# A change to a kernel

A Trainium2 kernel in raw Bass. Each change is traced through the code before it is run; then its result is given, and at the end why.

## The inputs

From the reference program:

~~~python
D_MODEL = 1024
BATCH = 1
SEQ = 256
DEPTH = 1
D_MIX = D_MODEL
GLA_HEADS = 4
GLA_HEAD_V = (D_MIX // 2) // GLA_HEADS
GLA_HEAD_K = GLA_HEAD_V // 2
GLA_GATE_RANK = 16
GLA_GATE_TAU = 16.0
GLA_CHUNK = 64
MOBA_HEADS = 4
MOBA_HEAD_DIM = (D_MIX - GLA_HEADS * GLA_HEAD_V) // MOBA_HEADS
MOBA_BLOCK = 256
MOBA_TOPK = 3
MOBA_QUERY_GROUP = 8
ROPE_THETA = 10000.0
D_FF = -(-8 * D_MODEL // (3 * 256)) * 256
EPS = 1e-6
GLA_QK = GLA_HEADS * GLA_HEAD_K
GLA_V = GLA_HEADS * GLA_HEAD_V
MOBA_W = MOBA_HEADS * MOBA_HEAD_DIM
IN_SIZES = (GLA_QK, GLA_QK, GLA_V, GLA_V, GLA_GATE_RANK, MOBA_W, MOBA_W, MOBA_W)
IN_OFFSETS = tuple(int(o) for o in np.cumsum((0,) + IN_SIZES))
D_IN_PROJ = IN_OFFSETS[-1]
kernel_name = "hymba_gla_moba_hybrid_block"
_drawn_inputs = setup_inputs
def setup_inputs(seed: int = 0) -> dict:
    key = jax.random.key(seed)
    ks = jax.random.split(key, 16)
    f32 = jnp.float32
    nrm = lambda k, shape, fan: jax.random.normal(k, shape, f32) * (fan ** -0.5)
    gain = lambda k, shape: 1.0 + 0.02 * jax.random.normal(k, shape, f32)
    x = jax.random.normal(ks[0], (BATCH, SEQ, D_MODEL), f32)
    offsets = jax.random.randint(ks[1], (BATCH, 1), 0, 1024, dtype=jnp.int32)
    positions = (offsets + jnp.arange(SEQ, dtype=jnp.int32)[None, :]).astype(jnp.int32)
    return {
        "x": x,
        "positions": positions,
        "norm1_gain": gain(ks[2], (DEPTH, D_MODEL)),
        "w_in": nrm(ks[3], (DEPTH, D_MODEL, D_IN_PROJ), D_MODEL),
        "w_gate_up": nrm(ks[4], (DEPTH, GLA_GATE_RANK, GLA_QK), GLA_GATE_RANK),
        "b_gate": 0.1 * jax.random.normal(ks[5], (DEPTH, GLA_QK), f32),
        "gla_out_gain": gain(ks[6], (DEPTH, GLA_HEAD_V)),
        "moba_out_gain": gain(ks[7], (DEPTH, MOBA_HEAD_DIM)),
        "w_out": nrm(ks[8], (DEPTH, D_MIX, D_MODEL), D_MIX),
        "norm2_gain": gain(ks[9], (DEPTH, D_MODEL)),
        "w_ffn_gate": nrm(ks[10], (DEPTH, D_MODEL, D_FF), D_MODEL),
        "w_ffn_up": nrm(ks[11], (DEPTH, D_MODEL, D_FF), D_MODEL),
        "w_ffn_down": nrm(ks[12], (DEPTH, D_FF, D_MODEL), D_FF),
        "final_norm_gain": gain(ks[13], (D_MODEL,)),
    }
def setup_inputs(seed=0):
    import zlib
    import numpy as np
    out = dict(_drawn_inputs(seed))
    spreads = {}
    factors = {'b_gate': 3.565,
     'gla_out_gain': 7.518,
     'moba_out_gain': 4.533,
     'norm2_gain': 4.757,
     'final_norm_gain': 2.75}
    for name, (base, spread) in spreads.items():
        noise = np.random.default_rng([zlib.crc32(name.encode()), seed]).standard_normal(out[name].shape)
        drawn = base * np.exp(spread * noise) if base else spread * noise
        out[name] = __import__('jax').numpy.asarray(drawn.astype(out[name].dtype))
    for name, factor in factors.items():
        out[name] = (out[name] * factor).astype(out[name].dtype)
    return out
~~~

## The kernel

This version passes the check below. Parts that the changes do not touch are left out, as marked.

~~~python
from contextlib import ExitStack
import numpy as np
import concourse.bass as bass
from concourse import mybir
P = 128
SEQ, D = 256, 1024
T = SEQ // P
KC = D // P
HEADS = 4
DV = 128
DK = 64
PAIRS = HEADS // 2
MID = P // 2
RANK = 16
TAU = 16.0
QK = HEADS * DK
W = HEADS * DV
HALF = DV // 2
D_FF = 2816
EPS = 1e-6
ROPE_THETA = 10000.0
GQK, GV, GR, LOW, MQ, MK, MV = np.cumsum([0, 2 * QK, W, W, RANK, W, W]).tolist()
BLOCKS = (GQK, MQ, MK, MV, GV, GR)
FF = 256
PHASES = D_FF // FF
UNIT = 2048
RAW, RING = 3, 6
IN_UNITS, OUT_UNITS = 2 * len(BLOCKS), 4
EARLY = 2
PHASE0 = IN_UNITS + OUT_UNITS
UNITS = PHASE0 + 3 * PHASES
LOOPED = (PHASES - 3) // 2
LOW_COPIES = [P, KC, P // (2 * RANK), RANK]
SCALE = float(DV) ** -0.5
GATE_UP_BANKS = ((0, 3), (2, 1))
SQUARE = 32
QUADS = 4
X2T_BANKS = (0, 3, 1, 2)
X3_PARTS = ((0, 0, 512), (0, 512, 1024), (1, 0, 512), (1, 512, 768), (1, 768, 1024))
LAST_BANKS = (2, 0)
ROOT_D = float(D) ** -0.5
OUT1_DVE = ((0, 384), (384, 704))
OUT1_ACT = (704, 1024)
MASKED = -3.0e38
PI_BELOW = float(np.nextafter(np.float32(np.pi), np.float32(0)))
MAGIC = 1.5 * 2.0 ** 23
NORM1_ROW, NORM2_ROW, GLA_ROW, MOBA_ROW, GAIN_ROWS = 0, KC, 2 * KC, 2 * KC + 1, 2 * KC + 2
TWO_PI_BITS, TWO_PI_SCALE = 0x6487ED5110B4611A62633145C, 96
def two_pi_parts(n):
    rest, parts = TWO_PI_BITS, []
    for _ in range(n):
        grain = 1 << max(rest.bit_length() - 12, 0)
        part = rest // grain * grain
        parts.append(float(part) / 2.0 ** TWO_PI_SCALE)
        rest -= part
    return parts
def phase_unit(j):
    return PHASE0 + 3 * j - (1 if j else 0)
def fill(u):
    return u // RAW + (1 if u % RAW >= EARLY else 0)
def build_block(nc, x, positions, norm1_gain, w_in, w_gate_up, b_gate, gla_out_gain, moba_out_gain,
                w_out, norm2_gain, w_ffn_gate, w_ffn_up, w_ffn_down, final_norm_gain, inv_freq, out):
    f32, f32r, i32 = mybir.dt.float32, mybir.dt.float32r, mybir.dt.int32
    ALU = mybir.AluOpType
    ACT = mybir.ActivationFunctionType
    AX = mybir.AxisListType
    with ExitStack() as ctx:
        def sb(name, shape, dt=f32):
            return ctx.enter_context(nc.sbuf_tensor(name, [P, *shape], dt))
        def sem(name):
            return ctx.enter_context(nc.semaphore(name))
        acc = ctx.enter_context(nc.psum_tensor("acc", [P, 4, 512], f32))
        aux = ctx.enter_context(nc.psum_tensor("aux", [P, 4, 512], f32))
# ... lines 74 to 76 left out
        x_sb = sb("x_sb", [T, D])
        aT_hi = sb("aT_hi", [KC, SEQ], f32r)
        aT_lo = sb("aT_lo", [KC, SEQ], f32r)
# ... lines 80 to 90 left out
        gains = sb("gains", [GAIN_ROWS])
# ... lines 92 to 116 left out
        reuse_b = sb("reuse_b", [1024])
        reuse_c = sb("reuse_c", [1536])
        reuse_d = sb("reuse_d", [1024])
# ... lines 120 to 145 left out
        hiddenT = reuse_c[:, 1024:1536]
        hidden = reuse_c[:, 512:1024].rearrange("p (t n) -> p t n", t=T)
        out_sb = reuse_e[:, :].rearrange("p (t n) -> p t n", t=T)
        m_raw = reuse_d[:, :].rearrange("p (t h d) -> p t h d", t=T, h=HEADS)
        o_moba = m_raw
        m_flat = reuse_d[:, :].rearrange("p (t n) -> p t n", t=T)
        m_rot = reuse_e[:, :].rearrange("p (w t h d) -> p w t h d", w=2, t=T, h=HEADS)
        s_0 = reuse_e[:, 0:512].rearrange("p (h k) -> p h k", h=HEADS)
        s_1 = reuse_e[:, 512:1536].rearrange("p (h k) -> p h k", h=HEADS)
        mT = reuse_f[:, :].rearrange("p (w h s) -> p w h s", w=2, h=HEADS)
        probT = reuse_f[:, 0:1536].rearrange("p (b h q) -> p b h q", b=3, h=HEADS)
        silu_r = reuse_f[:, 0:1024].rearrange("p (t h v) -> p t h v", t=T, h=HEADS)
        ang, turns, turns_lo, sin_arg = (reuse_e[:, n * T * HALF:(n + 1) * T * HALF] for n in range(4))
        x_loaded = [sem(f"x_loaded_{t}") for t in range(T)]
        rows_loaded = sem("rows_loaded")
        norm1_loaded = sem("norm1_loaded")
        low_loaded = sem("low_loaded")
        bias_loaded = sem("bias_loaded")
        first_loaded = [sem(f"first_loaded_{n}") for n in range(4 * EARLY)]
        warm_built = sem("warm_built")
        row0_hi_ready = sem("row0_hi_ready")
        up_zeroed = sem("up_zeroed")
        up_loaded = sem("up_loaded")
        pos_loaded = sem("pos_loaded")
        freq_loaded = sem("freq_loaded")
# ... lines 171 to 228 left out
        moba_in_psum = sem("moba_in_psum")
        update_in_psum = sem("update_in_psum")
        states_ready = sem("states_ready")
        gla_in_psum = sem("gla_in_psum")
        sq_ready = sem("sq_ready")
        silu_r_ready = sem("silu_r_ready")
        heads_ready = sem("heads_ready")
        headsT_in_psum = sem("headsT_in_psum")
        headsT_hi_ready = sem("headsT_hi_ready")
        headsT_lo_ready = sem("headsT_lo_ready")
        mixed_in_psum = sem("mixed_in_psum")
        x2_ready = sem("x2_ready")
        x2T_in_psum = sem("x2T_in_psum")
        x2T_hi_ready = sem("x2T_hi_ready")
        x2T_lo_ready = sem("x2T_lo_ready")
        gu_in_psum = sem("gu_in_psum")
        silu_ready = sem("silu_ready")
        hidden_ready = sem("hidden_ready")
        hiddenT_built = sem("hiddenT_built")
        hiddenT_in_psum = sem("hiddenT_in_psum")
        hiddenT_hi_ready = sem("hiddenT_hi_ready")
        hiddenT_lo_ready = sem("hiddenT_lo_ready")
        down_in_psum = sem("down_in_psum")
        x3_ready = sem("x3_ready")
        x3_sums_ready = sem("x3_sums_ready")
# ... lines 254 to 264 left out
        def _(sp):
            def load_first(n):
                sp.dma_start(raw[:, n // 4, (n % 4) * 512:(n % 4 + 1) * 512],
                             w_in[0, n * P:(n + 1) * P, BLOCKS[0]:BLOCKS[0] + 512]).then_inc(first_loaded[n], 16)
            for t in range(T):
                sp.dma_start(x_sb[:, t, :], x[0, t * P:(t + 1) * P, :]).then_inc(x_loaded[t], 16)
            for n in range(KC):
                load_first(n)
            def load_unit(slot, parts):
                for dst, src in parts:
                    sp.dma_start(dst, src).then_inc(raw_loaded[slot], 16)
            def rows_unit(slot, w, row, n_rows, col, width):
                buf = raw[:, slot, :].rearrange("p (k n) -> p k n", k=n_rows)
                half = n_rows // 2
                load_unit(slot, [(buf[:, h * half:(h + 1) * half, :],
                                  w[row + h * half * P:row + (h + 1) * half * P, col:col + width]
                                  .rearrange("(k p) n -> p k n", p=P)) for h in range(2)])
            def gate_up_unit(slot, j, h):
                buf = raw[:, slot, :].rearrange("p (k w n) -> p k w n", k=4, w=2)
                rows = slice(4 * P * h, 4 * P * (h + 1))
                load_unit(slot, [(buf[:, :, g, :], w[0, rows, bass.ds(j * FF, FF)].rearrange("(k p) n -> p k n", p=P))
                                 for g, w in enumerate((w_ffn_gate, w_ffn_up))])
            def down_unit(slot, j):
                buf = raw[:, slot, :].rearrange("p (k n) -> p k n", k=2)
                load_unit(slot, [(buf[:, k, :], w_ffn_down[0, bass.ds(j * FF + k * P, P), :]) for k in range(2)])
            def raw_free(u):
                if isinstance(u, int) and u < RAW + EARLY:
                    sp.wait_ge(first_lo_ready, 4 * (u - RAW + 1))
                else:
                    sp.wait_ge(lo_ready, u - RAW - EARLY + 1)
# ... lines 295 to 297 left out
            for row, n_rows, src in ((NORM2_ROW, KC, norm2_gain.rearrange("l (k p) -> (l k) p", p=P)),
                                     (GLA_ROW, 1, gla_out_gain), (MOBA_ROW, 1, moba_out_gain)):
                sp.dma_start(other_rows[row - KC:row - KC + n_rows, :], src).then_inc(rows_loaded, 16)
            sp.wait_ge(up_zeroed, 1)
            for n in range(2):
# ... lines 303 to 311 left out
            def ffn_units(j, u, slot, with_down=True):
                for h in range(2):
                    raw_free(u + h)
                    gate_up_unit((slot + h) % RAW, j, h)
                if with_down:
                    raw_free(u + 2)
                    down_unit((slot + 2) % RAW, j - 1)
            ffn_units(0, PHASE0, PHASE0, with_down=False)
            ffn_units(1, phase_unit(1), phase_unit(1))
            sp.wait_ge(x2_ready, 2 * T)
            sp.dma_start(gain_f, final_norm_gain.unsqueeze(0).to_broadcast([P, D])).then_inc(gain_f_loaded, 16)
            with sp.Fori(0, LOOPED) as i:
# ... lines 324 to 334 left out
        def _(pool):
            n_seq = [0]
            def then(ins):
                n_seq[0] += 1
                ins.then_inc(pool_seq, 1)
                pool.wait_ge(pool_seq, n_seq[0])
# ... lines 341 to 369 left out
            def wide_rstd(norm, t):
                pool.wait_ge(ss_ready, norm * T + t + 1)
                then(nc.gpsimd.tensor_scalar(ms[:, norm, t:t + 1], ss[:, norm, t:t + 1], 1.0 / D, EPS, ALU.mult, ALU.add))
                nc.gpsimd.tensor_tensor(rstd[:, norm, t:t + 1], ms[:, norm, t:t + 1], minus_half[:, 0:1],
                                        ALU.pow).then_inc(rstd_ready, 1)
# ... lines 375 to 379 left out
            pool.wait_ge(cum_in_psum, 1)
            nc.gpsimd.memset(reuse_b[:, :], 0.0).then_inc(a_zeroed, 1)
            for group in range(2):
                pool.wait_ge(ms_h_ready, group + 1)
# ... lines 384 to 400 left out
        def _(pe):
            def product(dst, k, t, right_hi, right_lo, first, last, left_hi=aT_hi, left_lo=aT_lo):
                tok = slice(t * P, (t + 1) * P)
                nc.tensor.matmul(dst, left_hi[:, k, tok], right_hi, start=first, stop=False)
                nc.tensor.matmul(dst, left_hi[:, k, tok], right_lo, start=False, stop=False)
                return nc.tensor.matmul(dst, left_lo[:, k, tok], right_hi, start=False, stop=last)
            def unit_ready(u):
                pe.wait_ge(hi_ready, u - EARLY + 1)
                pe.wait_ge(lo_ready, u - EARLY + 1)
            def weights(slot, width, k, lo=0, hi=None):
                hi = width if hi is None else hi
                return (w_hi[:, slot, k * width + lo:k * width + hi], w_lo[:, slot, k * width + lo:k * width + hi])
            def warm_up(n):
                for _ in range(n):
                    nc.tensor.matmul(acc[:, 2, 0:SEQ], warm[:, 0:P], warm, start=True, stop=True)
# ... lines 416 to 418 left out
            def x_transposed(t, banks):
                for bank in banks:
                    for k in (2 * bank, 2 * bank + 1):
                        last = nc.tensor.transpose(aux[:, bank, (k % 2) * SEQ + t * P:(k % 2) * SEQ + (t + 1) * P],
                                                   x_sb[:, t, k * P:(k + 1) * P], ident[:, :])
                    if t == T - 1:
                        last.then_inc(xT_in_psum, 1)
# ... lines 426 to 440 left out
            def first_row(k):
                right_hi, right_lo = weights(k // 4, 512, k % 4)
                toks = [slice(t * P, (t + 1) * P) for t in range(T)]
                pe.wait_ge(xT_hi_ready, k + 1)
                pe.wait_ge(first_hi_ready, k) if k else pe.wait_ge(row0_hi_ready, 1)
                for t in range(T):
                    nc.tensor.matmul(acc[:, t, :], aT_hi[:, k, toks[t]], right_hi, start=k == 0, stop=False)
# ... lines 448 to 457 left out
            def other_gains():
                pe.wait_ge(gains_ready, 1)
                pe.wait_ge(rows_loaded, 48)
                nc.tensor.transpose(aux[:, 3, 0:GAIN_ROWS - KC], other_rows[0:GAIN_ROWS - KC, :],
                                    ident[0:GAIN_ROWS - KC, 0:GAIN_ROWS - KC]).then_inc(gains_in_psum, 1)
            def gate_low():
                pe.wait_ge(low_hi_ready, 1)
                pe.wait_ge(low_lo_ready, 1)
                pe.wait_ge(xT_hi_ready, KC)
                pe.wait_ge(xT_lo_ready, KC)
                for k in range(KC):
                    left = w_hi[:, RING - 1, k * P:(k + 1) * P]
                    nc.tensor.matmul(aux[:, 2, 0:SEQ], left, aT_hi[:, k, :], start=k == 0, stop=False)
                    last = nc.tensor.matmul(aux[:, 2, 0:SEQ], left, aT_lo[:, k, :], start=False, stop=k == KC - 1)
                last.then_inc(low_in_psum, 1)
# ... lines 473 to 487 left out
            def transposes(bank, blocks):
                for n, src in enumerate(blocks):
                    last = nc.tensor.transpose(aux[:, bank, n * P:(n + 1) * P], src, ident[:, :])
                return last
            def logits():
                pe.wait_ge(lowT_ready, 1)
                pe.wait_ge(up_loaded, 32)
                for t in range(T):
                    last = nc.tensor.matmul(aux[:, 1, t * QK:(t + 1) * QK], lowT[:, t * P:(t + 1) * P], w_up[:, :], start=True, stop=True)
                last.then_inc(logits_in_psum, 1)
            def cumulate():
                pe.wait_ge(log_a_ready, 1)
                pe.wait_ge(consts_built, 1)
                nc.tensor.matmul(aux[:, 2, :], tri_mid[:, :], log_hi, start=True, stop=False)
                nc.tensor.matmul(aux[:, 2, :], tri_mid[:, :], log_lo, start=False, stop=True)
                for t, tri in enumerate((tri_rest, tri_cum)):
                    cols = slice(t * QK, (t + 1) * QK)
                    nc.tensor.matmul(aux[:, 3, cols], tri[:, :], log_hi[:, cols], start=True, stop=False)
                    last = nc.tensor.matmul(aux[:, 3, cols], tri[:, :], log_lo[:, cols], start=False, stop=True)
                last.then_inc(cum_in_psum, 1)
            def gla_transposed():
                pe.wait_ge(gla_ops_ready, 3)
                for bank, src in ((1, q_mid), (2, k_mid)):
                    transposes(bank, [src[:, t, pair * P:(pair + 1) * P] for pair in range(PAIRS)
                                      for t in range(T)]).then_inc(glaT_in_psum, 1)
                transposes(0, [q_cum[:, pair * P:(pair + 1) * P] for pair in range(PAIRS)]).then_inc(glaT_in_psum, 1)
            def moba_transposed(which):
                pe.wait_ge(rotated, which + 1)
                if which == 0:
                    pe.wait_ge(glaT_by_act, 3)
                else:
                    pe.wait_ge(mT_by_act, 1)
                    pe.wait_ge(mT_by_dve, 1)
                for n, bank in enumerate((3, 0)):
                    transposes(bank, [m_rot[:, which, t, h, :] for h in (2 * n, 2 * n + 1)
                                      for t in range(T)]).then_inc(mT_in_psum, 1)
            def gla_scores():
                pe.wait_ge(glaT_by_act, 2)
                pe.wait_ge(glaT_by_dve, 1)
                for t in range(T):
                    tok = slice(t * P, (t + 1) * P)
                    for pair in range(PAIRS):
                        col = (t * PAIRS + pair) * P
                        for par in range(2):
                            rows = slice(par * DK, (par + 1) * DK)
                            last = nc.tensor.matmul(aux[:, 1 + par, col:col + P], kiT[rows, pair, tok],
                                                    qdT[rows, pair, par, tok], start=True, stop=True)
                last.then_inc(a_in_psum, 1)
# ... lines 536 to 548 left out
            def probs_transposed():
                pe.wait_ge(probs_ready, 2)
                for bank, (s, k) in enumerate(((s_0, 0), (s_1, 0), (s_1, P))):
                    transposes(bank, [s[:, h, k:k + P] for h in range(HEADS)]).then_inc(probT_in_psum, 1)
            def moba_outputs():
                pe.wait_ge(probT_by_act, 2)
                pe.wait_ge(probT_by_dve, 1)
                pe.wait_ge(block_ready, 8)
                for t, bank in ((0, 3), (1, 0)):
                    for h in range(HEADS):
                        for k in range(t + 1):
                            last = nc.tensor.matmul(aux[:, bank, h * DV:(h + 1) * DV], probT[:, t + k, h, :],
                                                    mv[:, k, h * DV:(h + 1) * DV], start=k == 0, stop=k == t)
                    last.then_inc(moba_in_psum, 1)
            def gla_updates():
                pe.wait_ge(block_ready, 10)
                pe.wait_ge(gla_ops_ready, 4)
                for pair in range(PAIRS):
                    for par in range(2):
                        h, rows = 2 * pair + par, slice(par * DK, (par + 1) * DK)
                        cols = slice(h * DV, (h + 1) * DV)
                        last = nc.tensor.matmul(aux[rows, 1, cols], k_end[:, h * DK:(h + 1) * DK], gv[:, 0, cols],
                                                start=True, stop=True)
                last.then_inc(update_in_psum, 1)
            def gla_outputs():
                pe.wait_ge(a_ready, 2)
                pe.wait_ge(states_ready, 2)
                for t in range(T):
                    for h in range(HEADS):
                        cols = slice(h * DV, (h + 1) * DV)
                        last = nc.tensor.matmul(aux[:, 1 + t, cols], a_gla[:, t, h, :], gv[:, t, cols],
                                                start=True, stop=t == 0)
                        if t:
                            last = nc.tensor.matmul(aux[:, 1 + t, cols], qcT[:, h // 2, :], state[:, h, :],
                                                    start=False, stop=True)
                    last.then_inc(gla_in_psum, 1)
            def heads_transposed(group, banks):
                for t, bank in enumerate(banks):
                    n = 2 * group + t
                    pe.wait_ge(heads_ready, n + 1)
                    o = (o_moba, o_gla)[group]
                    transposes(bank, [o[:, t, h, :] for h in range(HEADS)]).then_inc(headsT_in_psum, 1)
            def out_product(t, group, n):
                for k in range(4):
                    u = IN_UNITS + 2 * group + k // 2
                    last = product(acc[:, 2 * t + n, :], group * HEADS + k, t,
                                   *weights(u % RING, D, k % 2, 512 * n, 512 * n + 512),
                                   group == 0 and k == 0, group == 1 and k == 3)
                    if t == 1 and n == 1 and k % 2:
                        last.then_inc(unit_used, 1)
                if group == 1 and not (t == 1 and n == 1):
                    last.then_inc(mixed_in_psum, 1)
            def x2_transposed(part):
                t, n = part // 2, part % 2
                pe.wait_ge(x2_ready, part + 1)
                transposes(X2T_BANKS[part], [x_sb[:, t, k * P:(k + 1) * P]
                                             for k in range(4 * n, 4 * n + 4)]).then_inc(x2T_in_psum, 1)
            def gate_up(slot, h, t, parity, midway=None):
                for k in range(4):
                    last = product(aux[:, GATE_UP_BANKS[parity][t], :], 4 * h + k, t, *weights(slot, 512, k),
                                   h == 0 and k == 0, h == 1 and k == 3)
                    if k == 1 and midway is not None:
                        midway()
                if t == 1:
                    last.then_inc(unit_used, 1)
                elif h == 1:
                    last.then_inc(gu_in_psum, 1)
            def last_hidden_transposed():
                pe.wait_ge(hidden_ready, PHASES * 2)
                transposes(1, [hidden[:, t, k * P:(k + 1) * P] for k in range(2)
                               for t in range(T)]).then_inc(hiddenT_in_psum, 1)
            def down_part(slot, t, lo_col, hi_col, first=False, last=False, ks=(0, 1), stop=False):
                left = (aT_hi, aT_lo) if last else (pT_hi, pT_lo)
                n = lo_col // 512
                for k in ks:
                    ins = product(acc[:, 2 * t + n, lo_col - 512 * n:hi_col - 512 * n], k, t,
                                  *weights(slot, D, k, lo_col, hi_col), first and k == 0, (last or stop) and k == 1, *left)
                return ins
            def hiddenT_ready(j):
                pe.wait_ge(hiddenT_hi_ready, j)
                pe.wait_ge(hiddenT_lo_ready, j)
            def down(slot, j, first=False):
                hiddenT_ready(j)
                for t in range(T):
                    for n in range(2):
                        last = down_part(slot, t, 512 * n, 512 * n + 512, first)
                last.then_inc(unit_used, 1)
            def gate_up_phase(u, slot, parity):
                for h in range(2):
                    unit_ready(u + h)
                    for t in range(T):
                        gate_up((slot + h) % RING, h, t, parity)
            def ffn_phase(j, u, slot, parity, first=False):
                gate_up_phase(u, slot, parity)
                unit_ready(u + 2)
                down((slot + 2) % RING, j, first=first)
# ... lines 645 to 656 left out
            for t in range(T):
                pe.wait_ge(headsT_hi_ready, t + 1)
                pe.wait_ge(headsT_lo_ready, t + 1)
                pe.wait_ge(block_ready, 10) if t == 0 else pe.wait_ge(silu_r_ready, 2)
                for n in range(2):
                    if t == 0 and n == 0:
                        unit_ready(IN_UNITS + 1)
                    if t == 1 and n == 1:
                        heads_transposed(1, (1, 2))
                    out_product(t, 0, n)
            unit_ready(IN_UNITS + 3)
            for t in range(T):
                pe.wait_ge(headsT_hi_ready, 2 + t + 1)
                pe.wait_ge(headsT_lo_ready, 2 + t + 1)
                for n in range(2):
                    out_product(t, 1, n)
                    if 2 * t + n > 0:
                        x2_transposed(2 * t + n - 1)
            for t in range(T):
                pe.wait_ge(x2T_hi_ready, (t + 1) * KC)
                pe.wait_ge(x2T_lo_ready, (t + 1) * KC)
                for h in range(2):
                    unit_ready(PHASE0 + h)
                    gate_up((PHASE0 + h) % RING, h, t, 0, (lambda: x2_transposed(3)) if t == 0 and h == 0 else None)
            ffn_phase(1, phase_unit(1), phase_unit(1), 1, first=True)
            with pe.Fori(0, LOOPED) as i:
                for a in range(2):
                    ffn_phase(i * 2 + (2 + a), i * 6 + phase_unit(2 + a), phase_unit(2 + a), a)
            j, u = PHASES - 1, phase_unit(PHASES - 1)
            gate_up_phase(u, u, j % 2)
            before, final = (u + 2) % RING, (UNITS - 1) % RING
            unit_ready(u + 2)
            hiddenT_ready(j)
            down_part(before, 0, 0, 512)
            down_part(before, 0, 512, D, ks=(0,))
            last_hidden_transposed()
# ... lines 693 to 705 left out
        def _(act):
            n_seq = [0]
            def then(ins):
                n_seq[0] += 1
                ins.then_inc(act_seq, 1)
                act.wait_ge(act_seq, n_seq[0])
# ... lines 712 to 714 left out
            nc.scalar.preload_act_table(ACT.Exp)
            def split_as(slot, fills, used=None):
                act.wait_ge(raw_loaded[slot % RAW], fills * 32)
                if used is not None:
                    act.wait_ge(unit_used, used)
                nc.scalar.copy(w_hi[:, slot % RING, :], raw[:, slot % RAW, :]).then_inc(hi_ready, 1)
            def split(u):
                split_as(u, fill(u), u - RING + 1 if u >= RING else None)
            def sum_squares(norm, t):
                nc.scalar.activation(reuse_f[:, t * D:(t + 1) * D], x_sb[:, t, :], ACT.Square,
                                     accum_out=ss[:, norm, t:t + 1]).then_inc(ss_ready, 1)
            def take_block(b, dst):
                for t in range(T):
                    if t == 0:
                        act.wait_ge(tile0_in_psum, b + 1)
                    else:
                        act.wait_ge(unit_used, 2 * b + 2)
                    act.wait_ge(rstd_ready, t + 1)
                    nc.scalar.activation(dst[:, t], acc[:, 2 * (b % 2) + t, :], ACT.Copy,
                                         scale=rstd[:, 0, t:t + 1]).then_inc(block_ready, 1)
            def take_xT(chunks):
                for k in chunks:
                    act.wait_ge(xT_in_psum, k // 2 + 1)
                    nc.scalar.mul(aT_hi[:, k, :], aux[:, k // 2, (k % 2) * SEQ:(k % 2 + 1) * SEQ],
                                  gains[:, NORM1_ROW + k:NORM1_ROW + k + 1]).then_inc(xT_hi_ready, 1)
            def split_first(n):
                act.wait_ge(first_loaded[n], 16)
                cols = slice((n % 4) * 512, (n % 4 + 1) * 512)
                nc.scalar.copy(w_hi[:, n // 4, cols], raw[:, n // 4, cols]).then_inc(first_hi_ready, 1)
            act.wait_ge(gains_ready, 1)
            take_xT((0, 1))
# ... lines 746 to 749 left out
            act.wait_ge(low_loaded, 16)
            nc.scalar.copy(low_w[:, :, :, 0, :], low_raw[:, :, :].unsqueeze(2).to_broadcast(LOW_COPIES)).then_inc(low_hi_ready, 1)
            split(2)
            for t in range(T):
# ... lines 754 to 778 left out
            act.wait_ge(glaT_in_psum, 1)
            nc.scalar.copy(qdT[0:DK, :, 0, :], aux[0:DK, 1, :].rearrange("p (a s) -> p a s", a=PAIRS)).then_inc(glaT_by_act, 1)
            act.wait_ge(glaT_in_psum, 2)
            nc.scalar.copy(kiT[:, :, :], aux[:, 2, :].rearrange("p (a s) -> p a s", a=PAIRS)).then_inc(glaT_by_act, 1)
            act.wait_ge(glaT_in_psum, 3)
            nc.scalar.copy(qcT[:, :, :], aux[:, 0, 0:PAIRS * P].rearrange("p (a s) -> p a s", a=PAIRS)).then_inc(glaT_by_act, 1)
            split(9)
            act.wait_ge(rotated, 1)
            take_block(2, m_flat)
            act.wait_ge(mT_in_psum, 1)
            nc.scalar.copy(mT[:, 0, 0:2, :], aux[:, 3, :].rearrange("p (h s) -> p h s", h=2)).then_inc(mT_by_act, 1)
            split(10)
            split(11)
            act.wait_ge(rotated, 2)
            act.wait_ge(mT_in_psum, 3)
            nc.scalar.copy(mT[:, 1, 0:2, :], aux[:, 3, :].rearrange("p (h s) -> p h s", h=2)).then_inc(mT_by_act, 1)
            split(12)
            take_block(3, mv)
# ... lines 797 to 805 left out
            for b in range(2):
                act.wait_ge(probT_in_psum, b + 1)
                nc.scalar.copy(probT[:, b, :, :], aux[:, b, :].rearrange("p (h q) -> p h q", h=HEADS)).then_inc(probT_by_act, 1)
            split(14)
            take_block(4, gv)
# ... lines 811 to 815 left out
            def take_headsT(group, banks):
                row = (MOBA_ROW, GLA_ROW)[group]
                base = group * HEADS
                for t, bank in enumerate(banks):
                    act.wait_ge(headsT_in_psum, 2 * group + t + 1)
                    nc.scalar.mul(aT_hi[:, base:base + HEADS, t * P:(t + 1) * P],
                                  aux[:, bank, :].rearrange("p (h q) -> p h q", h=HEADS),
                                  gains[:, row:row + 1]).then_inc(headsT_hi_ready, 1)
            def take_r(t):
                nc.scalar.activation(silu_r[:, t, :, :], acc[:, 2 + t, :].rearrange("p (h v) -> p h v", h=HEADS), ACT.Silu,
                                     scale=rstd[:, 0, t:t + 1]).then_inc(silu_r_ready, 1)
            act.wait_ge(tile0_in_psum, len(BLOCKS))
            take_r(0)
            take_headsT(0, (3, 0))
            act.wait_ge(ms_h_ready, 1)
            for t in range(T):
                act.wait_ge(gla_in_psum, t + 1)
                nc.scalar.activation(squares[:, t * W:(t + 1) * W], aux[:, 1 + t, :], ACT.Square).then_inc(sq_ready, 1)
            act.wait_ge(unit_used, IN_UNITS)
            take_r(1)
            split(17)
            take_headsT(1, (1, 2))
            def take_x2T(t):
                for k in range(KC):
                    act.wait_ge(x2T_in_psum, 2 * t + k // 4 + 1)
                    nc.scalar.mul(aT_hi[:, k, t * P:(t + 1) * P], aux[:, X2T_BANKS[2 * t + k // 4], (k % 4) * P:(k % 4 + 1) * P],
                                  gains[:, NORM2_ROW + k:NORM2_ROW + k + 1]).then_inc(x2T_hi_ready, 1)
            def take_gate(j, u, parity):
                for t in range(T):
                    if t == 0:
                        act.wait_ge(gu_in_psum, j + 1)
                    else:
                        act.wait_ge(unit_used, u + 2)
                    if isinstance(j, int):
                        act.wait_ge(rstd_ready, T + t + 1)
                    nc.scalar.activation(silu_g[:, t, :], aux[:, GATE_UP_BANKS[parity][t], 0:FF], ACT.Silu,
                                         scale=rstd[:, 1, t:t + 1]).then_inc(silu_ready, 1)
            split(18)
            split(19)
            take_x2T(0)
            sum_squares(1, 0)
            take_x2T(1)
            sum_squares(1, 1)
            split(20)
            take_gate(0, PHASE0, 0)
            def take_hiddenT(dst, src):
                nc.scalar.copy(dst, src.rearrange("p (k s) -> p k s", k=2)).then_inc(hiddenT_hi_ready, 1)
            def ffn_phase(j, u, fills, slot, parity, n_units=3):
                act.wait_ge(hiddenT_built, j)
                act.wait_ge(unit_used, u)
                take_hiddenT(pT_hi[:, :, :], hiddenT)
                for n in range(n_units):
                    split_as(slot + 3 + n, fills + (1 if (slot + n) % RAW >= EARLY else 0), u + (n + 4 - RING))
                take_gate(j, u, parity)
            ffn_phase(1, phase_unit(1), fill(phase_unit(2) + 1), phase_unit(1), 1)
# ... lines 871 to 878 left out
            def x3_squares(n):
                t, lo, hi = X3_PARTS[n]
                act.wait_ge(x3_ready, n + 1)
                nc.scalar.activation(reuse_f[:, t * D + lo:t * D + hi], x_sb[:, t, lo:hi], ACT.Square, scale=ROOT_D,
                                     accum_out=ss_f[:, n:n + 1]).then_inc(x3_sums_ready, 1)
# ... lines 884 to 886 left out
            act.wait_ge(gained, 1)
            nc.scalar.mul(out_sb[:, 0, 0:512], out_sb[:, 0, 0:512], rstd[:, 2, 0:1]).then_inc(out0_left_ready, 1)
            for n in range(2, 5):
                x3_squares(n)
            act.wait_ge(rstd_ready, 2 * T + 2)
            act.wait_ge(gained, 5)
            lo, hi = OUT1_ACT
            nc.scalar.mul(out_sb[:, 1, lo:hi], out_sb[:, 1, lo:hi], rstd[:, 2, 1:2]).then_inc(out1_right_ready, 1)
            act.wait_ge(out1_right_ready, 1)
            act.dma_start(out[0, P:SEQ, lo:hi], out_sb[:, 1, lo:hi]).then_inc(out_stored, 16)
        @block.vector
        def _(dve):
            n_seq = [0]
            def then(ins):
                n_seq[0] += 1
                ins.then_inc(dve_seq, 1)
                dve.wait_ge(dve_seq, n_seq[0])
            def split(u, slot=None):
                slot = u if slot is None else slot
                dve.wait_ge(hi_ready, u - EARLY + 1)
                nc.vector.tensor_tensor(w_lo[:, slot % RING, :], raw[:, slot % RAW, :],
                                        w_hi[:, slot % RING, :].bitcast(f32), ALU.subtract).then_inc(lo_ready, 1)
            def lo_of_scaled(out_lo, src, gain, hi):
                return nc.vector.scalar_tensor_tensor(out=out_lo, in0=src, scalar=gain, in1=hi.bitcast(f32),
                                                      op0=ALU.mult, op1=ALU.subtract)
            def take_xT(chunks):
                for k in chunks:
                    dve.wait_ge(xT_hi_ready, k // 2 * 2 + 2)
                    lo_of_scaled(aT_lo[:, k, :], aux[:, k // 2, (k % 2) * SEQ:(k % 2 + 1) * SEQ],
                                 gains[:, NORM1_ROW + k:NORM1_ROW + k + 1], aT_hi[:, k, :]).then_inc(xT_lo_ready, 1)
            def split_first(n):
                slot, cols = n // 4, slice((n % 4) * 512, (n % 4 + 1) * 512)
                if n:
                    dve.wait_ge(first_hi_ready, n)
                else:
                    dve.wait_ge(first_loaded[0], 16)
                    nc.vector.tensor_copy(w_hi[:, 0, cols], raw[:, 0, cols]).then_inc(row0_hi_ready, 1)
                    dve.wait_ge(row0_hi_ready, 1)
                nc.vector.tensor_tensor(w_lo[:, slot, cols], raw[:, slot, cols], w_hi[:, slot, cols].bitcast(f32),
                                        ALU.subtract).then_inc(first_lo_ready, 1)
            nc.vector.memset(warm.bitcast(f32), 0.0).then_inc(warm_built, 1)
            dve.wait_ge(gains_in_psum, 1)
            nc.vector.tensor_copy(gains[:, 0:KC], acc[:, 3, 0:KC]).then_inc(gains_ready, 1)
            dve.wait_ge(gains_ready, 1)
            dve.wait_ge(freq_in_psum, 1)
# ... lines 932 to 939 left out
            def nearest_turns():
                then(nc.vector.tensor_scalar(turns, ang, 1.0 / (2.0 * np.pi), MAGIC, ALU.mult, ALU.add))
                then(nc.vector.tensor_scalar(turns, turns, -MAGIC, None, ALU.add))
            def take_off(n, part):
                then(nc.vector.scalar_tensor_tensor(out=ang, in0=n, scalar=-part, in1=ang, op0=ALU.mult, op1=ALU.add))
            dve.wait_ge(pos_in_psum, 1)
# ... lines 946 to 960 left out
            dve.wait_ge(gains_in_psum, 2)
            nc.vector.tensor_copy(gains[:, KC:GAIN_ROWS], aux[:, 3, 0:GAIN_ROWS - KC]).then_inc(gains_ready, 1)
            take_off(turns_hi.bitcast(f32), two_pi_parts(5)[2])
            take_off(turns_lo, two_pi_parts(5)[2])
# ... lines 965 to 978 left out
            then(nc.vector.tensor_copy(log_hi, reuse_b[:, 512:1024]))
            nc.vector.tensor_tensor(log_lo, reuse_b[:, 512:1024], log_hi.bitcast(f32), ALU.subtract).then_inc(log_a_ready, 1)
            split(5)
            nearest_turns()
# ... lines 983 to 986 left out
            def rotate(which):
                dve.wait_ge(block_ready, 4 + 2 * which)
                dve.wait_ge(sin_ready, 1)
                cos, sin = (v[:, :, :].unsqueeze(2).to_broadcast([P, T, HEADS, HALF]) for v in (cos_t, sin_t))
                a, b = m_raw[:, :, :, 0:HALF], m_raw[:, :, :, HALF:DV]
                out_a, out_b = m_rot[:, which, :, :, 0:HALF], m_rot[:, which, :, :, HALF:DV]
                nc.vector.tensor_tensor(out_a, a, cos, ALU.mult)
                nc.vector.tensor_tensor(out_b, b, cos, ALU.mult)
                then(nc.vector.tensor_tensor(rot_tmp, b, sin, ALU.mult))
                then(nc.vector.tensor_tensor(out_a, out_a, rot_tmp, ALU.subtract))
                then(nc.vector.tensor_tensor(rot_tmp, a, sin, ALU.mult))
                nc.vector.tensor_tensor(out_b, out_b, rot_tmp, ALU.add).then_inc(rotated, 1)
# ... lines 999 to 1032 left out
            then(nc.vector.reduce_max(row_max[:, 0:HEADS], s_0, AX.X))
            nc.vector.tensor_scalar(neg_max[:, 0:HEADS], row_max[:, 0:HEADS], -SCALE, None, ALU.mult).then_inc(max_ready, 1)
            for n in range(2):
                dve.wait_ge(scores_in_psum, n + 2)
# ... lines 1037 to 1048 left out
            def head_squares(group):
                dve.wait_ge(sq_ready, 2 * group + 2)
                then(nc.vector.reduce_sum(ss_h[:, group, :], squares.rearrange("p (c v) -> p c v", v=DV), AX.X))
            def normed(group, t, bank, dst):
                factor = rstd_h[:, group, t * HEADS:(t + 1) * HEADS].unsqueeze(2).to_broadcast([P, HEADS, DV])
                return nc.vector.tensor_tensor(dst, aux[:, bank, :].rearrange("p (h v) -> p h v", h=HEADS), factor, ALU.mult)
# ... lines 1055 to 1061 left out
            for par in range(2):
                rows = slice(par * DK, (par + 1) * DK)
                own = (aux[rows, 1, :], state[rows, :, :].rearrange("p h v -> p (h v)"))
                src, dst = (v.rearrange("p (a e v) -> p a e v", a=PAIRS, e=2)[:, :, par, :] for v in own)
                nc.vector.tensor_copy(dst, src).then_inc(states_ready, 1)
            dve.wait_ge(rstd_h_ready, 1)
            for t, bank in ((0, 3), (1, 0)):
# ... lines 1069 to 1071 left out
            def take_headsT(group, banks):
                row = (MOBA_ROW, GLA_ROW)[group]
                base = group * HEADS
                for t, bank in enumerate(banks):
                    dve.wait_ge(headsT_hi_ready, 2 * group + t + 1)
                    dst = slice(base, base + HEADS), slice(t * P, (t + 1) * P)
                    lo_of_scaled(aT_lo[:, dst[0], dst[1]], aux[:, bank, :].rearrange("p (h q) -> p h q", h=HEADS),
                                 gains[:, row:row + 1], aT_hi[:, dst[0], dst[1]]).then_inc(headsT_lo_ready, 1)
            take_headsT(0, (3, 0))
            head_squares(1)
            nc.vector.tensor_scalar(ms_h[:, 1, :], ss_h[:, 1, :], 1.0 / DV, EPS, ALU.mult, ALU.add).then_inc(ms_h_ready, 1)
            dve.wait_ge(rstd_h_ready, 2)
            dve.wait_ge(silu_r_ready, 2)
            normed(1, 0, 1, o_gla[:, 0, :, :])
            then(normed(1, 1, 2, o_gla[:, 1, :, :]))
            for t in range(T):
                nc.vector.tensor_tensor(o_gla[:, t, :, :], o_gla[:, t, :, :], silu_r[:, t, :, :], ALU.mult).then_inc(heads_ready, 1)
            split(17)
            take_headsT(1, (1, 2))
            def residual(t, n, ready):
                cols = slice(512 * n, 512 * n + 512)
                nc.vector.tensor_tensor(x_sb[:, t, cols], acc[:, 2 * t + n, :], x_sb[:, t, cols], ALU.add).then_inc(ready, 1)
            def take_x2T(t):
                for k in range(KC):
                    dve.wait_ge(x2T_hi_ready, t * KC + k // 4 * 4 + 4)
                    tok = slice(t * P, (t + 1) * P)
                    lo_of_scaled(aT_lo[:, k, tok], aux[:, X2T_BANKS[2 * t + k // 4], (k % 4) * P:(k % 4 + 1) * P],
                                 gains[:, NORM2_ROW + k:NORM2_ROW + k + 1], aT_hi[:, k, tok]).then_inc(x2T_lo_ready, 1)
            for n in range(2):
                dve.wait_ge(mixed_in_psum, n + 1)
                residual(0, n, x2_ready)
            split(18)
            dve.wait_ge(mixed_in_psum, 3)
            residual(1, 0, x2_ready)
            take_x2T(0)
            dve.wait_ge(unit_used, PHASE0)
            residual(1, 1, x2_ready)
            take_x2T(1)
            split(19)
            split(20)
            def take_up(j, parity):
                for t in range(T):
                    dve.wait_ge(silu_ready, j * 2 + (t + 1))
                    nc.vector.scalar_tensor_tensor(out=hidden[:, t, :], in0=aux[:, GATE_UP_BANKS[parity][t], FF:2 * FF],
                                                   scalar=rstd[:, 1, t:t + 1], in1=silu_g[:, t, :],
                                                   op0=ALU.mult, op1=ALU.mult).then_inc(hidden_ready, 1)
            def build_hiddenT(j):
                dve.wait_ge(hidden_ready, j * 2)
                rows = hidden.rearrange("p t (k c i) -> p t k c i", k=2, c=QUADS)
                cols = hiddenT.rearrange("p (k t g i) -> p t k g i", k=2, t=T, g=QUADS)
                for g in range(QUADS):
                    for c in range(QUADS):
                        last = nc.vector.transpose(cols[SQUARE * c:SQUARE * (c + 1), :, :, g, :],
                                                   rows[SQUARE * g:SQUARE * (g + 1), :, :, c, :])
                last.then_inc(hiddenT_built, 1)
            def take_hiddenT(j, hi, lo, src):
                dve.wait_ge(hiddenT_hi_ready, j)
                nc.vector.tensor_tensor(lo, src.rearrange("p (k s) -> p k s", k=2), hi.bitcast(f32),
                                        ALU.subtract).then_inc(hiddenT_lo_ready, 1)
            def ffn_phase(j, u, slot, parity, n_units=3):
                build_hiddenT(j)
                take_hiddenT(j, pT_hi[:, :, :], pT_lo[:, :, :], hiddenT)
                for n in range(n_units):
                    split(u + 3 + n, slot + 3 + n)
                take_up(j, parity)
# ... lines 1137 to 1143 left out
            def x3_part(n):
                t, lo, hi = X3_PARTS[n]
                dve.wait_ge(down_in_psum, n + 1)
                if n < 3:
                    residual(t, lo // 512, x3_ready)
                else:
                    dve.wait_ge(partial_added, 1)
                    nc.vector.tensor_tensor(x_sb[:, t, lo:hi], aux[:, LAST_BANKS[n - 3], 0:hi - lo], x_sb[:, t, lo:hi],
                                            ALU.add).then_inc(x3_ready, 1)
            def gain_part(n):
                t, lo, hi = X3_PARTS[n]
                dve.wait_ge(x3_ready, n + 1)
                nc.vector.tensor_tensor(out_sb[:, t, lo:hi], x_sb[:, t, lo:hi], gain_f[:, lo:hi], ALU.mult).then_inc(gained, 1)
            dve.wait_ge(gain_f_loaded, 16)
            for n in range(2):
# ... lines 1159 to 1180 left out
_INS = ["x", "positions", "norm1_gain", "w_in", "w_gate_up", "b_gate", "gla_out_gain", "moba_out_gain", "w_out",
        "norm2_gain", "w_ffn_gate", "w_ffn_up", "w_ffn_down", "final_norm_gain"]
def kernel(**inputs):
# ... lines 1184 to 1190 left out
    args = [nc.dram_tensor(f"in_{name}", a.shape, _mybir.dt.from_np(a.dtype), kind="ExternalInput").ap()
            for name, a in arrays.items()]
    out = nc.dram_tensor("out", (1, SEQ, D), _mybir.dt.float32, kind="ExternalOutput").ap()
# ... lines 1194 to 1197 left out
~~~

## The check

Each version is built for the chip and then run in the instruction-level simulator with its race detector on. The run must end, and the outputs must be finite and agree with the reference within bounds. A version can fail by a data race, a semaphore race, a deadlock, NaN or inf, wrong values, a read of memory that it has not written, or a refusal by the build. The simulator fills memory that was never written with NaN and refuses most reads of bytes that still belong to an earlier tile. The race detector takes semaphore waits and drains, with what follows from them, as order. Queue order serves between TensorE's matmuls and transposes, except in the row-tile case below; on another engine it does not order a compute instruction's write after an earlier compute instruction's read, whatever the distance. It also counts as data races, when nothing orders them, two engines on one PSUM bank and 32-partition quadrant, reads included; two matmuls from different row tiles of one tiling mode into one bank and quadrant; and two Pool instructions in which different Q7 cores both read or both write the same 16 partitions, the cores being counted from each operand's start partition. A wait on an engine's compute instruction covers its earlier compute instructions. Most reads of SBUF or PSUM bytes last written under another tensor's name are refused, padding included.

## Change 1, to the kernel above

~~~diff
--- before.py
+++ after.py
@@ -35,7 +35,8 @@
 GATE_UP_BANKS = ((0, 3), (2, 1))
 SQUARE = 32
 QUADS = 4
-X2T_BANKS = (0, 3, 1, 2)
+MOVED = (2, 3)
+X2T_BANKS = (3, 2)
 X3_PARTS = ((0, 0, 512), (0, 512, 1024), (1, 0, 512), (1, 512, 768), (1, 768, 1024))
 LAST_BANKS = (2, 0)
 ROOT_D = float(D) ** -0.5
@@ -155,6 +156,8 @@
         mT = reuse_f[:, :].rearrange("p (w h s) -> p w h s", w=2, h=HEADS)
         probT = reuse_f[:, 0:1536].rearrange("p (b h q) -> p b h q", b=3, h=HEADS)
         silu_r = reuse_f[:, 0:1024].rearrange("p (t h v) -> p t h v", t=T, h=HEADS)
+        x2T_left = reuse_b[:, :].rearrange("p (t k s) -> p t k s", t=T, k=4)
+        x2_squares = reuse_d[:, 0:512].rearrange("p (c k i) -> p c k i", c=QUADS, i=SQUARE)
         ang, turns, turns_lo, sin_arg = (reuse_e[:, n * T * HALF:(n + 1) * T * HALF] for n in range(4))
         x_loaded = [sem(f"x_loaded_{t}") for t in range(T)]
         rows_loaded = sem("rows_loaded")
@@ -238,6 +241,9 @@
         headsT_lo_ready = sem("headsT_lo_ready")
         mixed_in_psum = sem("mixed_in_psum")
         x2_ready = sem("x2_ready")
+        x2_squares_ready = sem("x2_squares_ready")
+        x2T_by_act = sem("x2T_by_act")
+        x2T_by_dve = sem("x2T_by_dve")
         x2T_in_psum = sem("x2T_in_psum")
         x2T_hi_ready = sem("x2T_hi_ready")
         x2T_lo_ready = sem("x2T_lo_ready")
@@ -598,11 +604,9 @@
                         last.then_inc(unit_used, 1)
                 if group == 1 and not (t == 1 and n == 1):
                     last.then_inc(mixed_in_psum, 1)
-            def x2_transposed(part):
-                t, n = part // 2, part % 2
-                pe.wait_ge(x2_ready, part + 1)
-                transposes(X2T_BANKS[part], [x_sb[:, t, k * P:(k + 1) * P]
-                                             for k in range(4 * n, 4 * n + 4)]).then_inc(x2T_in_psum, 1)
+            def x2_right_transposed(t):
+                pe.wait_ge(x2_ready, 2 * t + 2)
+                transposes(X2T_BANKS[t], [x_sb[:, t, k * P:(k + 1) * P] for k in range(4, KC)]).then_inc(x2T_in_psum, 1)
             def gate_up(slot, h, t, parity, midway=None):
                 for k in range(4):
                     last = product(aux[:, GATE_UP_BANKS[parity][t], :], 4 * h + k, t, *weights(slot, 512, k),
@@ -670,14 +674,15 @@
                 pe.wait_ge(headsT_lo_ready, 2 + t + 1)
                 for n in range(2):
                     out_product(t, 1, n)
-                    if 2 * t + n > 0:
-                        x2_transposed(2 * t + n - 1)
+                    if t == 1 and n == 0:
+                        x2_right_transposed(0)
             for t in range(T):
-                pe.wait_ge(x2T_hi_ready, (t + 1) * KC)
-                pe.wait_ge(x2T_lo_ready, (t + 1) * KC)
                 for h in range(2):
                     unit_ready(PHASE0 + h)
-                    gate_up((PHASE0 + h) % RING, h, t, 0, (lambda: x2_transposed(3)) if t == 0 and h == 0 else None)
+                    pe.wait_ge(x2T_hi_ready, t * KC + h * 4 + 4)
+                    pe.wait_ge(x2T_lo_ready, t * KC + h * 4 + 4)
+                    gate_up((PHASE0 + h) % RING, h, t, 0,
+                            (lambda: x2_right_transposed(1)) if t == 0 and h == 0 else None)
             ffn_phase(1, phase_unit(1), phase_unit(1), 1, first=True)
             with pe.Fori(0, LOOPED) as i:
                 for a in range(2):
@@ -835,11 +840,24 @@
             take_r(1)
             split(17)
             take_headsT(1, (1, 2))
-            def take_x2T(t):
-                for k in range(KC):
-                    act.wait_ge(x2T_in_psum, 2 * t + k // 4 + 1)
-                    nc.scalar.mul(aT_hi[:, k, t * P:(t + 1) * P], aux[:, X2T_BANKS[2 * t + k // 4], (k % 4) * P:(k % 4 + 1) * P],
-                                  gains[:, NORM2_ROW + k:NORM2_ROW + k + 1]).then_inc(x2T_hi_ready, 1)
+            def take_x2T(t, k, src):
+                nc.scalar.mul(aT_hi[:, k, t * P:(t + 1) * P], src,
+                              gains[:, NORM2_ROW + k:NORM2_ROW + k + 1]).then_inc(x2T_hi_ready, 1)
+            def take_x2T_left(t):
+                act.wait_ge(x2T_by_dve, t + 1)
+                for k in range(4):
+                    take_x2T(t, k, x2T_left[:, t, k, :])
+            def take_x2T_right(t):
+                act.wait_ge(x2T_in_psum, t + 1)
+                for k in range(4, KC):
+                    take_x2T(t, k, aux[:, X2T_BANKS[t], (k - 4) * P:(k - 3) * P])
+            def move_x2_squares():
+                act.wait_ge(x2_squares_ready, 1)
+                for g in MOVED:
+                    for c in range(QUADS):
+                        last = nc.scalar.copy(x2T_left[SQUARE * c:SQUARE * (c + 1), 1, :, SQUARE * g:SQUARE * (g + 1)],
+                                              x2_squares[SQUARE * g:SQUARE * (g + 1), c, :, :])
+                last.then_inc(x2T_by_act, 1)
             def take_gate(j, u, parity):
                 for t in range(T):
                     if t == 0:
@@ -852,9 +870,13 @@
                                          scale=rstd[:, 1, t:t + 1]).then_inc(silu_ready, 1)
             split(18)
             split(19)
-            take_x2T(0)
+            take_x2T_left(0)
+            take_x2T_right(0)
+            move_x2_squares()
             sum_squares(1, 0)
-            take_x2T(1)
+            act.wait_ge(x2T_by_act, 1)
+            take_x2T_left(1)
+            take_x2T_right(1)
             sum_squares(1, 1)
             split(20)
             take_gate(0, PHASE0, 0)
@@ -1091,22 +1113,45 @@
             def residual(t, n, ready):
                 cols = slice(512 * n, 512 * n + 512)
                 nc.vector.tensor_tensor(x_sb[:, t, cols], acc[:, 2 * t + n, :], x_sb[:, t, cols], ALU.add).then_inc(ready, 1)
-            def take_x2T(t):
-                for k in range(KC):
-                    dve.wait_ge(x2T_hi_ready, t * KC + k // 4 * 4 + 4)
-                    tok = slice(t * P, (t + 1) * P)
-                    lo_of_scaled(aT_lo[:, k, tok], aux[:, X2T_BANKS[2 * t + k // 4], (k % 4) * P:(k % 4 + 1) * P],
-                                 gains[:, NORM2_ROW + k:NORM2_ROW + k + 1], aT_hi[:, k, tok]).then_inc(x2T_lo_ready, 1)
-            for n in range(2):
-                dve.wait_ge(mixed_in_psum, n + 1)
-                residual(0, n, x2_ready)
+            def take_x2T(t, k, src):
+                tok = slice(t * P, (t + 1) * P)
+                lo_of_scaled(aT_lo[:, k, tok], src, gains[:, NORM2_ROW + k:NORM2_ROW + k + 1],
+                             aT_hi[:, k, tok]).then_inc(x2T_lo_ready, 1)
+            def take_x2T_left(t):
+                for k in range(4):
+                    dve.wait_ge(x2T_hi_ready, t * KC + k + 1)
+                    take_x2T(t, k, x2T_left[:, t, k, :])
+            def take_x2T_right(t):
+                dve.wait_ge(x2T_hi_ready, (t + 1) * KC)
+                for k in range(4, KC):
+                    take_x2T(t, k, aux[:, X2T_BANKS[t], (k - 4) * P:(k - 3) * P])
+            def turn_x2_left(t, groups):
+                rows = x_sb[:, t, 0:512].rearrange("p (k c i) -> p k c i", k=4, c=QUADS)
+                for g in groups:
+                    for c in range(QUADS):
+                        last = nc.vector.transpose(x2T_left[SQUARE * c:SQUARE * (c + 1), t, :, SQUARE * g:SQUARE * (g + 1)],
+                                                   rows[SQUARE * g:SQUARE * (g + 1), :, c, :])
+                return last
             split(18)
+            dve.wait_ge(mixed_in_psum, 1)
+            residual(0, 0, x2_ready)
+            dve.wait_ge(x2_ready, 1)
+            turn_x2_left(0, (0, 1))
+            dve.wait_ge(mixed_in_psum, 2)
+            residual(0, 1, x2_ready)
+            turn_x2_left(0, (2, 3)).then_inc(x2T_by_dve, 1)
             dve.wait_ge(mixed_in_psum, 3)
             residual(1, 0, x2_ready)
-            take_x2T(0)
+            dve.wait_ge(x2_ready, 3)
+            nc.vector.transpose(x2_squares, x_sb[:, 1, 0:512].rearrange("p (k c i) -> p c k i", k=4, c=QUADS)
+                                ).then_inc(x2_squares_ready, 1)
+            take_x2T_left(0)
+            take_x2T_right(0)
             dve.wait_ge(unit_used, PHASE0)
             residual(1, 1, x2_ready)
-            take_x2T(1)
+            turn_x2_left(1, [g for g in range(QUADS) if g not in MOVED]).then_inc(x2T_by_dve, 1)
+            take_x2T_left(1)
+            take_x2T_right(1)
             split(19)
             split(20)
             def take_up(j, parity):
~~~

### Trace

1. Hunks in order.
 - Constants: `MOVED = (2, 3)`; `X2T_BANKS` shrinks to `(3, 2)`, indexed by t.
 - Views: `x2T_left` on all of `reuse_b` (2·4·128 = 1024 columns); `x2_squares` on `reuse_d[:, 0:512]`.
 - Three semaphores: `x2_squares_ready`, `x2T_by_act`, `x2T_by_dve`.
 - PE: only columns 512:1024 of x2 are transposed, into aux bank 3 (t=0) and bank 2 (t=1); `gate_up` waits by half.
 - ACT: left chunks read `x2T_left`, right chunks read aux; `move_x2_squares` is added.
 - DVE: 32x32 transposes build `x2T_left`; `split(18)` moves ahead of the residuals.

2. Index check of the DVE route. `rows` splits a feature as k·128 + 32c + i. For g=0, c=3, rows 0:32 (tokens) go to partitions 96:128, columns 0:32 of each k. So partition 32c+i of chunk k holds feature 128k+32c+i for token 32g+s, which is the wanted transpose; g=3, c=0 puts tokens 96:128 on partitions 0:32. For t=1, the single 128-partition transpose relies on blocks turning independently, as the Trainium skill's VectorE page states (32×32 blocks only). So `x2_squares[32g+i, c, k, s]` holds token 32g+s, feature 128k+32c+i. The copy sends `[32g.., c]` to partitions 32c and columns 32g, the same layout. ACT covers g=2,3; `[g for g in range(QUADS) if g not in MOVED]` gives 0,1. All 128 columns are written.

3. Operand legality. Each DVE transpose has one SBUF input, starts at a multiple of 32 and stays fp32, the same form as `build_hiddenT`. The wide one has the pattern [128, 4, 4, 32] on both sides. The ACT copies are SBUF to SBUF on 32 partitions, with output and input in different quadrants; no page forbids that. `scalar_tensor_tensor` in the left path has both SBUF inputs starting at partition 0.

4. Are the old contents of `reuse_b` still wanted? Pool's `memset(reuse_b...)` with `a_zeroed` points to `a_gla`, read by `gla_outputs` on PE. The first DVE write comes after `dve.wait_ge(mixed_in_psum, 1)`, raised by `out_product(0, 1, 0)`, whose operands need `headsT` group 1, made from `gla_outputs`. PE completes matmuls in order, so that wait covers the reads. `reuse_d` holds `o_moba`, read by `heads_transposed(0, ...)`, earlier still; `x2_squares` is written after `mixed_in_psum` 3. Earlier DVE accesses pass through PE to the same waits.

5. Does anything later write these buffers? SP loads `gain_f` (1024 columns) after `x2_ready` 4, and its definition is left out. If it shared `reuse_d` or `reuse_b`, ACT's move or the left reads for t=1 would be unordered with that DMA. The printed lines do not place it there; this stays an unseen risk and carries no verdict.

6. DVE chain by values. `residual(0, 0)` gives `x2_ready` 1, waited before turning groups 0,1. Groups 2,3 read the same columns 0:512, while `residual(0, 1)` writes 512:1024. `x2T_by_dve` 1 sits on the last transpose and covers the earlier eight. `x2_ready` 3 is waited before the wide transpose. The t=1 turns follow `residual(1, 1)` and read only columns already covered by value 3.

7. ACT and DVE handover. ACT left(0) waits `x2T_by_dve` 1 and raises `x2T_hi_ready` 1..4; right(0) waits `x2T_in_psum` 1 and raises 5..8. Left(1) gives 9..12 after `act.wait_ge(x2T_by_act, 1)` and `x2T_by_dve` 2; right(1) gives 13..16. DVE left(t) waits t·8+k+1: 1..4, then 9..12. So DVE reads ACT-moved columns only after ACT itself waited for them, closing both the same-engine and cross-engine read-after-write. DVE right waits 8, then 16.

8. Could ACT overwrite `aT_hi` while PE still reads heads? For token tile 0, `x2T_by_dve` 1 follows `mixed_in_psum` 2, so both n of group 1, t=0 are finished and group 0 earlier. For tile 1, `x2T_by_dve` 2 follows `unit_used` 16, raised by the last `out_product(1, 1, 1)`. The DVE low parts follow the same counts.

9. PSUM banks. Bank 3's prior readers are the group 0 headsT takes, closed by `headsT_hi_ready`/`headsT_lo_ready`. Bank 2's are those of group 1, closed by value 4 of each. `gate_up` t=0 writes bank 0 while ACT or DVE reads bank 3 or 2. Gate_up t=1 writes bank 3 only after low count 12, above the 8 that ends bank 3's readers. Phase 1 opens bank 2 after 16. Within a bank, DVE begins once ACT's four reads are counted, so the two do not collide. The midway transposes target bank 2, so bank 0's open sum keeps its bits.

10. Deadlock? PE waits `x2_ready` 2 after `out_product(1, 1, 0)`; DVE needs `mixed_in_psum` 2, already issued. The midway wait for `x2_ready` 4 needs DVE past left(0) and right(0), which need ACT, whose inputs are `x2T_by_dve` 1 and `x2T_in_psum` 1, both earlier. The moved `split(18)` needs ACT's `split(18)`: `unit_used` 13 comes from group 0, and raw unit 18 needs `lo_ready` 14. ACT's `split(19)` needs `lo_ready` 15 and `unit_used` 14. No cycle forms.

11. Removed waits. `sum_squares(1, 0)` needs both halves of tile 0: `x2T_in_psum` 1 follows PE's `x2_ready` 2. `sum_squares(1, 1)` follows `x2T_in_psum` 2, hence `x2_ready` 4. `x3_part` later rewrites `x_sb`; the DVE transpose reads reach it through ACT, PE and `down_in_psum`. All three new semaphores have one incrementing engine.

12. Weighing: no printed line gives a fault. The riskiest new access is DVE's read of the ACT-moved half of `x2T_left[:, 1]`; `act.wait_ge(x2T_by_act, 1)` ahead of `x2T_hi_ready` 9 closes it. The unseen placement of `gain_f` is the remaining doubt, and it would appear as a data race. The forecast is a pass.

Verdict before the run: it passes the check (chance of passing: 74 in 100).

### Result

The version passed the check. It also gave the right result on a Trainium2 chip.

## Why change 1 passed

A near version failed with a data race:

~~~text
PsumBankConflict: PSUM bank conflict (core 0): DVE READ(aux) and the earlier Activation READ(aux) both use PSUM bank 7, partitions 0-31, and nothing orders them: the earlier instruction is Activation instruction #90 and engine DVE is only synchronized with Activation instructions through #87.
Prior Instruction I-1613 : ACT Activation out=[dt.float32r@aT_hi_set+1792:[[2048, 128], [1, 128]]] in=[dt.float32@aux_set+1920:[[2048, 128], [1, 128]], 0, dt.float32@gains_set+15:[[18, 128], [1, 1]], 0] func=ActivationFunctionType.Identity  update:S[x2T_hi_ready]++1
[cut]
~~~

From that version to this one:

~~~diff
--- before.py
+++ after.py
@@ -1123,6 +1123,6 @@
                     take_x2T(t, k, x2T_left[:, t, k, :])
             def take_x2T_right(t):
+                dve.wait_ge(x2T_hi_ready, (t + 1) * KC)
                 for k in range(4, KC):
-                    dve.wait_ge(x2T_hi_ready, t * KC + k + 1)
                     take_x2T(t, k, aux[:, X2T_BANKS[t], (k - 4) * P:(k - 3) * P])
             def turn_x2_left(t, groups):
~~~

It could most easily have broken where ACT and DVE both read one transposed bank. In `take_x2T_right`, ACT makes four reads of `X2T_BANKS[t]`, each raising `x2T_hi_ready`; DVE reads the same four column blocks. `dve.wait_ge(x2T_hi_ready, (t + 1) * KC)` holds DVE until 8 for tile 0 and 16 for tile 1, when all four ACT reads have completed.

The near version waited `t * KC + k + 1` for each chunk, so only 5 before chunk 4. Its message names ACT #90: `aux_set+1920` is 3·512 + 384, aux bank 3, and gain column 15 is `NORM2_ROW` 8 plus chunk 7. DVE was synchronized only through #87, likely ACT's read of chunk 4; the DVE read is likely that of chunk 4 too. Different columns do not help: the rule is one bank and quadrant, reads included. It stands in the check text and the message, and the Trainium skill's PSUM page reports reads against reads colliding on trn2.

The left half keeps `t * KC + k + 1` safely, since `x2T_left` is SBUF, where the check counts no conflict between an ACT read and a DVE read.

The trace in hindsight. The forecast was right. Step 9 decided it: "DVE begins once ACT's four reads are counted", with step 7's "DVE right waits 8, then 16". Those values recount correctly and are what the near version lacked. Step 12 ranked another access as riskiest, the ACT-moved half of `x2T_left`; its closing wait also holds. No step that bears on the result is false; step 3 is loose in putting every ACT copy across quadrants, since the copies with c equal to g (2 and 3) stay in one. Step 5 left the placement of `gain_f` open and step 4 took `a_gla` as lying in `reuse_b` on a left-out definition; the simulator's race detector reported no race there, and the chip run gave the right result.

To carry over. When two engines read neighbouring columns of one PSUM bank, check that the second engine's wait counts all of the first's reads of that bank, not just the read of its own chunk; per-chunk waits suit sources in SBUF, or chunks that lie in different banks.
